# A change to a kernel

A Trainium2 kernel in Tile. Each change is traced through the code before it is run; then its result is given, and at the end why.

## The inputs

From the reference program:

~~~python
D_MODEL = 2048
BATCH = 1
SEQ = 256
DEPTH = 1
CHUNK = 64
N_MEM = 256
HG_WIDTH = D_MODEL // 2
HG_KDIM = 128
HG_HEADS = HG_WIDTH // HG_KDIM
HG_VDIM = HG_WIDTH // HG_HEADS
LRU_WIDTH = D_MODEL // 2
LRU_BLOCKS = 8
LRU_BLOCK = LRU_WIDTH // LRU_BLOCKS
CONV_WIDTH = 4
LRU_C = 8.0
XA_HEADS = 4
XA_HEAD_DIM = D_MODEL // XA_HEADS
D_FF = 256 * ((8 * D_MODEL // 3 + 255) // 256)
N_BRANCH = 2
IN_COLS = 4 * HG_WIDTH + 2 * LRU_WIDTH + N_BRANCH * D_MODEL
EPS = 1e-6
kernel_name = 'hybrid_hgrn2_rglru_gated_merge_macaron'
~~~

The reference program's inputs, by name, type and shape:

~~~text
x: float32 [1, 256, 2048]
mem: float32 [1, 256, 2048]
ffn1_norm: float32 [1, 2048]
ffn1_w_up: float32 [1, 2048, 11264]
ffn1_w_down: float32 [1, 5632, 2048]
mix_norm: float32 [1, 2048]
w_in: float32 [1, 2048, 10240]
b_gate: float32 [1, 2, 2048]
hgrn_lb_logits: float32 [2, 1024]
hgrn_norm: float32 [1, 1024]
conv_w: float32 [1, 4, 1024]
conv_b: float32 [1, 1024]
lru_wa: float32 [1, 8, 128, 128]
lru_ba: float32 [1, 1024]
lru_wx: float32 [1, 8, 128, 128]
lru_bx: float32 [1, 1024]
lru_lambda: float32 [1, 1024]
w_branch_a: float32 [1, 1024, 2048]
w_branch_b: float32 [1, 1024, 2048]
w_out: float32 [1, 2048, 2048]
xattn_norm: float32 [1, 2048]
mem_norm: float32 [1, 2048]
xattn_wq: float32 [1, 2048, 2048]
xattn_wkv: float32 [1, 2048, 4096]
xattn_wo: float32 [1, 2048, 2048]
ffn2_norm: float32 [1, 2048]
ffn2_w_up: float32 [1, 2048, 11264]
ffn2_w_down: float32 [1, 5632, 2048]
final_norm: float32 [2048]
~~~

## The kernel

This version passes the check below. Parts that the changes do not touch are left out, as marked.

~~~python
from contextlib import ExitStack, contextmanager
from itertools import count
import concourse.bass as bass
import concourse.tile as tile
from concourse import mybir
from concourse._compat import with_exitstack
F32 = mybir.dt.float32
F32R = mybir.dt.float32r
ACT = mybir.ActivationFunctionType
ALU = mybir.AluOpType
P = 128
T = 256
D = 2048
KT = D // P
DFF = 5632
FT = DFF // P
NG = DFF // 512
EPS = 1e-6
HEADS = 4
HD = D // HEADS
LEVELS = [1, 2, 4, 8, 16, 32, 64]
BACC = {"dynamic_dma_scratch_size": 1024}
VEC = {}
_at = 0
for _name, _n in [
    ("ffn1_norm", 16), ("mix_norm", 16), ("xattn_norm", 16), ("mem_norm", 16),
    ("ffn2_norm", 16), ("hgrn_norm", 8), ("lb0", 8), ("lb1", 8), ("lam", 8), ("conv_w", 32),
    ("conv_b", 8), ("ba", 8), ("bx", 8),
    ("ident", P), ("masks", 32 + 16 * 5),
]:
    VEC[_name] = (_at, _n)
    _at += _n
NVEC = _at
PAD = 16
def ffn_order(every=False):
    out = [(("mixed" if p > 5 else "fast") if every else "plain", 0, p) for p in range(8)]
    down = [("down", 0, 1, c, 0) for c in range(4)]
    for g in range(1, NG):
        if every:
            out += [("fast", g, p) for p in (1, 3, 4, 0, 2, 5, 6, 7)]
        elif g < 3:
            out += [(("mixed", "fast")[p % 2], g, p) for p in (0, 1, 2, 3, 5, 4, 7, 6)]
        else:
            out += [("mixed" if p == 0 or g == 3 and p == 6 else "fast", g, p)
                    for p in ((1, 3, 0, 4, 2, 6, 5, 7) if g == 3 else (1, 3, 4, 0, 2, 5, 6, 7))]
        if g > 2 and g % 2:
            down = [("down", g - 2, 2, c, b) for c in range(4) for b in (g - 2, g - 1)]
        n = 2 if g < 3 else 4
        out, down = out + down[:n], down[n:]
    return out + [("down", NG - 2, 2, c, b) for c in range(4) for b in (NG - 2, NG - 1)]
def adds(name, e):
    return name == "ffn1" and e[0] == "fast" and e[1] > 3 and e[2] in (3, 4, 5, 6)
def sums_ready(name, e):
    made = () if e[1] < 3 else (0, 5, 7) if e[1] % 2 else (0, 3, 5, 7)
    return name == "ffn2" and e[0] == "fast" and e[2] not in made
@with_exitstack
def block_kernel(ctx: ExitStack, tc: tile.TileContext, xT, xin, memT, vec, gfin, bgate, lruw, wu1, wd1, win, wv,
                 wg, wab, wout, wq, wk, wvm, wo, wu2, wd2, out_):
    nc = tc.nc
    pe, dve, act, sp = nc.tensor, nc.vector, nc.scalar, nc.sync
    def pool(name, bufs, **kw):
        return ctx.enter_context(tc.tile_pool(name=name, bufs=bufs, **kw))
    const = pool("const", 1)
    rawp = pool("raw", 3)
    hp = pool("h", 3)
    lp = pool("l", 3)
    slots = pool("slots", 22)
    small = pool("small", 2)
    psum = pool("psum", 8, space=bass.MemoryType.PSUM)
    kept = pool("kept", 1, space=bass.MemoryType.DRAM)
    scoped = {}
    @contextmanager
    def scope(**pools):
        with ExitStack() as inner:
            for name, bufs in pools.items():
                scoped[name] = inner.enter_context(tc.tile_pool(name=name, bufs=bufs, reuse_waits="tile"))
            yield
            for name in pools:
                del scoped[name]
    def slot(dt=F32, name="slot"):
        return slots.tile([P, 1024], dt, name=name, tag="slot")
    def t1(name="t1"):
        return scoped["tmp"].tile([P, T], F32, name=name, tag="t1")
    def bank(name="acc"):
        return psum.tile([P, 512], F32, name=name, tag="acc")
    vt = const.tile([P, NVEC], F32, name="vt")
    small_n = VEC["ident"][0]
    act.dma_start(vt[:, :small_n], vec[:, :small_n])
    def col(name, i=0, n=1):
        a = VEC[name][0] + i
        return vt[:, a:a + n]
    ones = const.tile([P, P], F32, name="ones")
    dve.memset(ones, 1.0)
    warm = bank("warm")
    for _ in range(16):
        pe.matmul(warm[:, :P], ones, ones, start=True, stop=True)
    eps = const.tile([P, 1], F32, name="eps")
    act.activation(eps, ones[:, :1], ACT.Copy, scale=EPS)
    xt = [const.tile([P, 4 * T], F32, name=f"x{q}") for q in range(4)]
    x = [xt[k // 4][:, (k % 4) * T:(k % 4 + 1) * T] for k in range(KT)]
    ident = col("ident", 0, P)
    done = {}
    def split(h, l, raw):
        done["high"] = act.activation(h, raw, ACT.Copy).ins
        done["low"] = dve.tensor_tensor(out=l, in0=raw, in1=h.bitcast(F32), op=ALU.subtract).ins
    def split_tiles():
        return hp.tile([P, 2048], F32R, name="h", tag="h"), lp.tile([P, 2048], F32R, name="l", tag="l")
    plan, ahead, made_ahead = [], [], []
    orders = {"ffn1": ffn_order(), "ffn2": ffn_order(every=True)}
    def plan_ffn(name, wu, wd):
        for e in orders[name]:
            src = wd[e[4], e[3]] if e[0] == "down" else wu[e[1], e[2]]
            kind = "fast" if e[0] == "fast" else "added" if e[:2] == ("mixed", 3) else "plain"
            if e[0] == "down" and 0 < e[4] < NG - 1 and e[4] % 2 == 0 and e[3] % 2:
                kind = "added"
            if adds(name, e):
                kind = "fast added"
            if sums_ready(name, e):
                kind = "ready"
                t = kept.tile([P, 2048], F32, name=f"t{e[1]}_{e[2]}")
                made_ahead.append((src, t))
                src = src, t
            plan.append(((name,) + e, src, kind))
    def plan_columns(name, w, which):
        plan.extend(((name, i), w[i], "plain") for i in which)
    def plan_rows(name, w, g):
        plan.extend(((name, g, kq), w[g, kq], "plain") for kq in range(w.shape[1]))
    plan_ffn("ffn1", wu1, wd1)
    first_middle = len(plan)
    for hf in range(2):
# ... lines 131 to 146 left out
    plan_ffn("ffn2", wu2, wd2)
    head, rest = [], {}
    def make_ahead(src, to):
        t = scoped["prep"].tile([P, 2048], F32, name="prep", tag="prep")
        nc.gpsimd.dma_start(t, src)
        yield
        b = [t[:, i * 512:(i + 1) * 512] for i in range(4)]
        with tc.issue_after(done["low"]):
            for o, x, y in ((1, 0, 1), (0, 0, 2), (2, 2, 1), (3, 3, 2)):
                dve.tensor_tensor(out=b[o], in0=b[x], in1=b[y], op=ALU.subtract)
        nc.gpsimd.dma_start(to, t)
        yield
    under_way = []
    def beside(i):
        if under_way and (i >= under_way[0][0] or "prep" not in scoped):
            next(under_way.pop(0)[1])
        if made_ahead and "prep" in scoped and i >= turn[0] and i < first_second - 4:
            turn[0] = i + (3 + len(made_ahead) % 2 if "scores" in scoped else 3 if len(made_ahead) % 3 else 2)
            steps = make_ahead(*made_ahead.pop(0))
            next(steps)
            under_way.append((i + (2 if "scores" in scoped else 3), steps))
    turn = [first_middle + 2]
    planned = count()
    in_turn = ExitStack()
    def weights(*key):
        while plan and len(ahead) < 2:
            i = next(planned)
            k, src, kind = plan.pop(0)
            if i == 0:
                in_turn.enter_context(tc.manual_schedule(engines={sp.engine, act.engine, dve.engine}))
            if i < len(head):
                head[i]()
            if plan and plan[0][2] == "added":
                begun.append(begin_added(plan[0][1]))
            ahead.append((k, prepare(src, kind, 4 if i < 4 else 1)))
            if i in rest:
                rest[i]()
            beside(i)
            if i == 7:
                in_turn.close()
        k, w = ahead.pop(0)
        assert k == key, (k, key)
        return w
    begun = []
    loads = count()
    def raw_tile():
        if "raw2" in scoped and next(loads) % 5 > 2:
            return scoped["raw2"].tile([P, 2048], F32, name="raw2", tag="raw2")
        return rawp.tile([P, 2048], F32, name="raw", tag="raw")
    def begin_added(src):
        raw = raw_tile()
        l = lp.tile([P, 2048], F32R, name="l", tag="l")
        sp.dma_start(raw, src)
        act.activation(l, raw, ACT.Copy, scale=-1.0)
        nc.gpsimd.dma_start(l, src, accum_op=ALU.add)
        return raw, l
    def prepare(src, kind, cuts=1):
        if kind == "added":
            raw, l = begun.pop(0)
            h = hp.tile([P, 2048], F32R, name="h", tag="h")
            done["high"] = act.activation(h, raw, ACT.Copy).ins
            return h, l
        raw = raw_tile()
        n = 2048 // cuts
        if kind == "plain":
            h, l = split_tiles()
            for a in range(0, 2048, n):
                sp.dma_start(raw[:, a:a + n], src[:, a:a + n])
                split(h[:, a:a + n], l[:, a:a + n], raw[:, a:a + n])
            return h, l
        if kind == "ready":
            src, t = src
            sp.dma_start(raw[:, 512:], src[:, 512:])
            td = raw_tile()
            sp.dma_start(td, t)
        else:
            sp.dma_start(raw, src)
            if "raw2" in scoped:
                td = raw_tile()
            else:
                td = scoped["wide"].tile([P, 2048], F32, name="td", tag="wide")
            two = [v[:, a:a + 1024].rearrange("p (i n) -> p i n", i=2) for v, a in ((td, 0), (raw, 512))]
            dve.tensor_tensor(out=two[0], in0=raw[:, None, :512].broadcast_to([P, 2, 512]), in1=two[1],
                              op=ALU.subtract)
            dve.tensor_tensor(out=td[:, 1024:1536], in0=raw[:, 1024:1536], in1=td[:, :512], op=ALU.subtract)
            dve.tensor_tensor(out=td[:, 1536:], in0=raw[:, 1536:], in1=td[:, 1024:1536], op=ALU.subtract)
        h, l = split_tiles()
        if kind != "fast added":
            split(h[:, 512:], l[:, 512:], raw[:, 512:])
        else:
            act.activation(l[:, 512:], raw[:, 512:], ACT.Copy, scale=-1.0)
            nc.gpsimd.dma_start(l[:, 512:], src[:, 512:], accum_op=ALU.add)
            done["high"] = act.activation(h[:, 512:], raw[:, 512:], ACT.Copy).ins
        th = hp.tile([P, 2048], F32R, name="h", tag="h")
        if "wide" in scoped:
            tl = scoped["wide"].tile([P, 2048], F32R, name="tl", tag="wide")
        else:
            tl = lp.tile([P, 2048], F32R, name="tl", tag="l")
        for a in (0, 1024):
            split(th[:, a:a + 1024], tl[:, a:a + 1024], td[:, a:a + 1024])
        return (h, l), (th, tl)
    def product(xs, *ws, late=()):
        accs = [bank() for _ in ws]
        def part(acc, w, ks):
            h, l = w
            for k in ks:
                pe.matmul(acc, h[:, k * P:(k + 1) * P], xs[k], start=k == 0, stop=False)
            flush(late)
            for k in ks:
                done["product"] = pe.matmul(acc[:, :T], l[:, k * P:(k + 1) * P], xs[k][:, :T], start=False,
                                            stop=k == KT - 1).ins
        parts = [range(KT)] if len(ws) == 1 else [range(KT - 4), range(KT - 4, KT)]
        for ks in parts:
            for acc, w in zip(accs, ws):
                part(acc, w, ks)
        return accs
    def two_ahead(xs, name, i, at, late=()):
        if i == at:
            both = product(xs, weights(name, i), weights(name, i + 1), late=late)
            two_ahead.next = both[1]
            return both[0]
        return two_ahead.next if i == at + 1 else product(xs, weights(name, i))[0]
    def rows_product(accs, xs, w, k0, first, last):
        terms = [(xs[k0 + j], t, j) for j in range(4) for t in range(2)]
        h, l = ([v[:, j * 512:(j + 1) * 512] for j in range(4)] for v in w)
        for x, t, j in terms:
            pe.matmul(accs[t], x[:, t * P:][:, :P], h[j], start=first and j == 0, stop=False)
            pe.matmul(accs[t], x[:, T + t * P:][:, :P], h[j], start=False, stop=False)
        for x, t, j in terms:
            done["product"] = pe.matmul(accs[t], x[:, t * P:][:, :P], l[j], start=False, stop=last and j == 3).ins
    def flush(late):
        while late:
            late.pop(0)()
    def summed(acc, out=None, by=None):
        lo = t1("lo")
        act.activation(lo, acc[:, T:], ACT.Copy)
        out = t1("sum") if out is None else out
        dve.tensor_tensor(out=out, in0=acc[:, :T], in1=lo, op=ALU.add)
        if by is not None:
            dve.tensor_tensor(out=out, in0=out, in1=by, op=ALU.mult)
        return out
    class Operands:
        def __init__(self):
            self.tiles = []
            self.cur = None
        def new(self):
            if len(self.tiles) % 2 == 0:
                self.cur = slot(F32R, "ops")
            t = self.cur[:, (len(self.tiles) % 2) * 512:][:, :512]
            self.tiles.append(t)
            return t
        def add(self, src, gain=None):
            t = self.new()
            if gain is None:
                act.activation(t[:, :T], src, ACT.Copy)
                dve.tensor_tensor(out=t[:, T:], in0=src, in1=t[:, :T].bitcast(F32), op=ALU.subtract)
            else:
                act.activation(t[:, :T], src, ACT.Copy, scale=gain)
                dve.scalar_tensor_tensor(out=t[:, T:], in0=src, scalar=gain, in1=t[:, :T].bitcast(F32),
                                         op0=ALU.mult, op1=ALU.subtract)
            return t
        def add_two(self, acc):
            a = self.new()
            self.new()
            ov = self.cur.rearrange("p (z s c) -> p z s c", z=2, s=2)
            av = acc.rearrange("p (z c) -> p z c", z=2)
            act.activation(ov[:, :, 0], av, ACT.Copy)
            dve.tensor_tensor(out=ov[:, :, 1], in0=av, in1=ov[:, :, 0].bitcast(F32), op=ALU.subtract)
    class Squares:
        def __init__(self):
            self.ss = None
        def add(self, src):
            if self.ss is None:
                self.ss = small.tile([P, T], F32, name="ss", tag="ss", bufs=1)
                act.activation(self.ss, src, ACT.Square)
            else:
                s = t1("sq")
                act.activation(s, src, ACT.Square)
                dve.tensor_tensor(out=self.ss, in0=self.ss, in1=s, op=ALU.add)
        def rstd(self):
            acc = bank()
            pe.matmul(acc[:, :T], ones, self.ss, start=True, stop=True)
            std = t1("std")
            act.activation(std, acc[:, :T], ACT.Sqrt, bias=eps, scale=1.0 / D)
            r = small.tile([P, T], F32, name="rstd", tag="rstd", bufs=2)
            dve.reciprocal(out=r, in_=std)
            return r
        def rstd_tokens(self):
            acc = bank()
            for t in range(2):
                pe.matmul(acc[:, t:t + 1], self.ss[:, t * P:(t + 1) * P], ones[:, :1], start=True, stop=True)
            std = small.tile([P, 2], F32, name="stdt", tag="stdt")
            act.activation(std, acc[:, :2], ACT.Sqrt, bias=eps, scale=1.0 / D)
            r = small.tile([P, 2], F32, name="rtok", tag="rtok")
            dve.reciprocal(out=r, in_=std)
            return r
    FFN1_POOLS = dict(wide=3, hd=1, xd=2)
    FFN2_POOLS = dict(wide=2, raw2=2, hid=1, hd=1)
    class TokenSquares:
        def __init__(self):
            self.ss = small.tile([P, 8 + PAD], F32, name="sst", tag="sst")[:, :8]
        def add(self, c, ts=range(2)):
            for t in ts:
                name = "hd" if "hd" in scoped else "tmp2"
                junk = scoped[name].tile([P, 512], F32, name="junk", tag=name)
                act.activation(junk, xt[c][:, t * 512:(t + 1) * 512], ACT.Square,
                               accum_out=self.ss[:, t * 4 + c:t * 4 + c + 1])
        def rstd_tokens(self, ts=range(2)):
            std = small.tile([P, 2], F32, name="stdt", tag="stdt")
            r = small.tile([P, 2], F32, name="rtok", tag="rtok")
            a, n = ts[0], len(ts)
            s, q = std[:, a:a + n], r[:, a:a + n]
            dve.tensor_reduce(out=s, in_=self.ss[:, 4 * a:4 * (a + n)].rearrange("p (t c) -> p t c", t=n),
                              axis=mybir.AxisListType.X, op=ALU.add)
            act.activation(s, s, ACT.Sqrt, bias=eps, scale=1.0 / D)
            dve.reciprocal(out=q, in_=s)
            return r
    def root_ready(x):
        root = small.tile([P, 1], F32, name="root", tag="root")
        act.activation(root, x[:, :1], ACT.Abs)
        act.activation(root, root, ACT.Sqrt)
    def by_feature(r):
        diag = t1("diag")
        for t in range(2):
            dve.tensor_scalar(out=diag[:, t * P:(t + 1) * P], in0=ident, scalar1=r[:, t:t + 1], scalar2=None,
                              op0=ALU.mult)
        acc = bank()
        pe.matmul(acc[:, :T], ones, diag, start=True, stop=True)
        o = small.tile([P, T], F32, name="rstd", tag="rstd", bufs=2)
        act.activation(o, acc[:, :T], ACT.Copy)
        return o
    def turned(tile, which=range(2)):
        accs = [bank() for _ in which]
        for y, acc in zip(which, accs):
            for z in range(2):
                for t in range(2):
                    pe.transpose(acc[:, z * T + t * P:][:, :P], tile[:, t * 512 + (2 * y + z) * P:][:, :P], ident)
        return accs
    def normed(ops, c, gain):
        accs = turned(xt[c])
        for m in range(4):
            ops.add(accs[m // 2][:, m % 2 * T:][:, :T], col(gain, 4 * c + m))
    BOTH = [2, 4, 6]
    xd = []
    def operand_pairs(src, gain, q, xg, out, every=False):
        for a in src:
            i = len(out)
            g = xg[:, i * 512:(i + 1) * 512]
            for z in range(2):
                act.activation(g[:, z * T:][:, :T], a[:, z * T:(z + 1) * T], ACT.Copy,
                               scale=col(gain, 4 * q + 2 * i + z))
            h, l = slot(F32R, "xh"), slot(F32R, "xl")
            split(h[:, :512], l[:, :512], g)
            less = None if i else (h[:, 512:768], l[:, 512:768])
            if every:
                less = None
                if q == 3:
                    if not i:
                        xd.append(slot(F32R, "xd"))
                    less = [xd[-1][:, a:a + 256] for a in (512 * i, 512 * i + 256)]
            elif 2 * q + i in BOTH:
                n = 512 * (BOTH.index(2 * q + i) % 2)
                if not n:
                    xd.append(scoped["xd"].tile([P, 1024], F32R, name="xd", tag="xd"))
                less = [xd[-1][:, a:a + 256] for a in (n, n + 256)]
            out.append(((h, l), less))
        def sums(which=((0, "less"), (0, "sums"), (1, "less"), (1, "sums"))):
            s = slot(name="xs")
            for i, ((h, l), less) in enumerate(out):
                a = [xg[:, i * 512 + j * P:][:, :P] for j in range(4)]
                def made(h, l, n, at, terms):
                    o = [s[:, at + j * P:][:, :P] for j in range(n)]
                    for j, (x, y, op) in enumerate(terms(o)):
                        dve.tensor_tensor(out=o[j], in0=x, in1=y, op=op)
                    split(h, l, s[:, at:at + n * P])
                if less and (i, "less") in which:
                    made(*less, 2, 0, lambda o: ((a[0], a[1], ALU.subtract), (a[2], a[3], ALU.subtract)))
                if (every or i or 2 * q in BOTH) and (i, "sums") in which:
                    if not every and not i and len(which) > 1:
                        s = slot(name="xs")
                    made(h[:, 512:], l[:, 512:], 4, 512 * i,
                         lambda o: ((a[1], a[3], ALU.add), (o[0], a[0], ALU.subtract),
                                    (a[1], a[0], ALU.subtract), (a[2], o[1], ALU.subtract)))
        return sums
    held = []
    def three(products, last=0, hold=False):
        for acc, (ah, al), (bh, bl), start, _ in products:
            pe.matmul(acc, ah, bh, start=start, stop=False)
            pe.matmul(acc, al, bh, start=False, stop=False)
        for acc, (ah, al), (bh, bl), _, stop in held + products[last:] + ([] if hold else products[:last]):
            pe.matmul(acc, ah, bl, start=False, stop=stop)
        held[:] = products[:last] if hold else []
    def part(pair, i, n):
        return [v[:, i * n:(i + 1) * n] for v in pair]
    PRODUCTS = {
        "fast": [(0, 1, 0), (2, 3, 1), (7, 2, 2), (4, 4, 3), (6, 5, 4), (5, 6, 5), (3, 7, 6)],
        "ready": [(0, 1, 0), (2, 3, 1), (7, 2, 2), (4, 5, 3), (6, 4, 4), (5, 6, 5), (3, 7, 6)],
        "mixed": [(0, 1, 1), (2, 3, 1), (1, 1, 6), (3, 3, 6), (1, 0, 3), (3, 2, 3), (-1, 0, 2), (-2, 2, 2)],
        "plain": [(0, 0, 1), (1, 0, 2), (0, 1, 0), (1, 1, 3), (2, 2, 1), (3, 2, 2), (2, 3, 0), (3, 3, 3)],
    }
    def ffn(name, pairs, sq, then, begin=(), sums=()):
        order = orders[name]
        uses = {}
        for e in order:
            if e[0] != "down":
                for i, (_, _, n) in enumerate(PRODUCTS[e[0]]):
                    uses.setdefault((e[1], n), []).append((e[2], i))
        hids, accs = {}, {}
        late = []
        rstd = None
        def activate(sg, gate, up, t):
            act.activation(sg, gate, ACT.Silu, scale=rstd[:, t:t + 1])
            dve.scalar_tensor_tensor(out=sg, in0=up, scalar=rstd[:, t:t + 1], in1=sg, op0=ALU.mult, op1=ALU.mult)
        def turn(g, hid):
            for y in range(2):
                acc = bank()
                for z in range(2):
                    for t in range(2):
                        pe.transpose(acc[:, z * T + t * P:][:, :P], hid[t][:, (2 * y + z) * P:][:, :P], ident)
                o = slot(F32R, "hidop")
                ov = o.rearrange("p (z s c) -> p z s c", z=2, s=2)
                av = acc.rearrange("p (z c) -> p z c", z=2)
                act.activation(ov[:, :, 0], av, ACT.Copy)
                dve.tensor_tensor(out=ov[:, :, 1], in0=av, in1=ov[:, :, 0].bitcast(F32), op=ALU.subtract)
                hids[2 * g + y] = o
        def tick():
            for i in range(len(late)):
                n, f = late.pop(0)
                if n > 1:
                    late.append((n - 1, f))
                else:
                    f()
        for at, e in enumerate(order):
# ... lines 480 to 482 left out
            if kind != "down":
# ... lines 484 to 496 left out
                if ends or last:
                    if ends or kind == "plain":
                        if "hid" in scoped:
                            ev = [scoped[n].tile([P, 1024], F32, name=n, tag=n) for n in ("hid", "hd")]
                            e0, e3, e1, e2 = (v[:, i:i + 512] for v in ev for i in (0, 512))
                        else:
                            ev = scoped["wide"].tile([P, 2048], F32, name="ev", tag="wide")
# ... lines 504 to 511 left out
                if last:
                    if kind == "plain":
                        activate(e0, accs[0], accs[1], 0)
                        activate(e3, accs[3], accs[2], 1)
# ... lines 516 to 523 left out
            else:
                first, n, c, block = e[1:]
                if block == first:
                    accs["down"] = [bank(), bank()]
                for t in range(2):
                    products = []
                    for k in range(4):
                        a = hids[2 * block + k // 2][:, k % 2 * 512:][:, :512]
                        products.append((accs["down"][t], (a[:, t * P:][:, :P], a[:, T + t * P:][:, :P]),
                                         part(w, k, 512), block == first and k == 0, block == first + n - 1 and k == 3))
                    three(products)
                    if block == first + n - 1:
                        o = xt[c][:, t * 512:(t + 1) * 512]
                        done["residual"] = dve.scalar_tensor_tensor(out=o, in0=accs["down"][t], scalar=0.5, in1=o,
                                                                    op0=ALU.mult, op1=ALU.add).ins
                        if block == NG - 1:
                            then(c, t)
# ... lines 541 to 544 left out
            tick()
    pairs1, sq1 = [], TokenSquares()
    xq, sums1 = {}, []
    def head_x(p):
        q = p // 2
        if p % 2 == 0:
            xq[q] = slot(name="xf"), slot(name="xg"), []
        src, xg, out = xq[q]
        a = p % 2 * 512
        sp.dma_start(src[:, a:a + 512], xT[:, p * 512:(p + 1) * 512])
        sums = operand_pairs([src[:, a:a + 512]], "ffn1_norm", q, xg, out)
        if p % 2:
            sums1.append(sums)
        pairs1.append(out[-1])
    def head_residual(i):
        for c in (2 * i, 2 * i + 1):
            for t in range(2):
                sp.dma_start(xt[c][:, t * 512:(t + 1) * 512], xin[t * P:(t + 1) * P, c * 512:(c + 1) * 512])
            sq1.add(c)
        if i:
            sp.dma_start(vt[:, small_n:NVEC], vec[:, small_n:])
    head += [lambda p=p: head_x(p) for p in range(8)]
    for i in range(2):
        rest[4 + i] = lambda i=i: head_residual(i)
    for q, i in enumerate((3, 7, 8, 9)):
        rest[i] = lambda q=q: sums1[q](((0, "less"), (1, "sums")))
    def late_sums(q):
        with tc.issue_after(done["low"]):
            sums1[q](((0, "sums"),))
    for q, i in ((1, 16), (2, 17), (3, 26)):
        rest[i] = lambda q=q: late_sums(q)
    par = const.tile([P, 96], F32, name="par")
    lb, oml, c8, nc8 = (par[:, i * 8:(i + 1) * 8] for i in range(4))
    w = [par[:, 32 + i * 8:40 + i * 8] for i in range(8)]
    def parameters():
        l0, l1, lam = col("lb0", 0, 8), col("lb1", 0, 8), col("lam", 0, 8)
        dve.tensor_tensor(out=w[0], in0=l0, in1=l1, op=ALU.max)
        dve.tensor_tensor(out=w[1], in0=l0, in1=w[0], op=ALU.subtract)
        dve.tensor_tensor(out=w[2], in0=l1, in1=w[0], op=ALU.subtract)
        act.activation(w[1], w[1], ACT.Exp)
        act.activation(w[2], w[2], ACT.Exp)
        dve.tensor_tensor(out=w[2], in0=w[1], in1=w[2], op=ALU.add)
        dve.reciprocal(out=w[2], in_=w[2])
        dve.tensor_tensor(out=lb, in0=w[1], in1=w[2], op=ALU.mult)
        dve.tensor_scalar(out=oml, in0=lb, scalar1=-1.0, scalar2=1.0, op0=ALU.mult, op1=ALU.add)
        act.activation(w[3], lam, ACT.Abs)
        act.activation(w[3], w[3], ACT.Exp, scale=-1.0)
        dve.tensor_scalar(out=w[4], in0=w[3], scalar1=2.0, scalar2=None, op0=ALU.add)
        dve.reciprocal(out=w[4], in_=w[4])
        dve.tensor_tensor(out=w[4], in0=w[3], in1=w[4], op=ALU.mult)
        dve.tensor_tensor(out=w[5], in0=w[4], in1=w[4], op=ALU.mult)
        dve.tensor_scalar(out=w[6], in0=w[5], scalar1=1.0 / 19, scalar2=None, op0=ALU.mult)
        for k in range(8, 0, -1):
            dve.scalar_tensor_tensor(out=w[6], in0=w[6], scalar=1.0 / (2 * k + 1), in1=w[5],
                                     op0=ALU.add, op1=ALU.mult)
        dve.scalar_tensor_tensor(out=w[6], in0=w[6], scalar=1.0, in1=w[4], op0=ALU.add, op1=ALU.mult)
        dve.tensor_scalar(out=w[7], in0=lam, scalar1=0.0, scalar2=None, op0=ALU.min)
        dve.scalar_tensor_tensor(out=w[7], in0=w[6], scalar=-2.0, in1=w[7], op0=ALU.mult, op1=ALU.add)
        dve.tensor_scalar(out=c8, in0=w[7], scalar1=8.0, scalar2=None, op0=ALU.mult)
        dve.tensor_scalar(out=nc8, in0=w[7], scalar1=-8.0, scalar2=None, op0=ALU.mult)
    xs2, sq2 = Operands(), TokenSquares()
    late2 = []
    def to_mix(c, t):
# ... lines 608 to 610 left out
        if c == 0:
            with tc.issue_after(done["residual"]):
                parameters()
        if c == 2:
            root_ready(xt[c])
        if c < 3:
            normed(xs2, c, "mix_norm")
        else:
            late2.append(lambda: normed(xs2, c, "mix_norm"))
    with scope(**FFN1_POOLS):
        ffn("ffn1", pairs1, sq1, to_mix)
    middle = ExitStack()
    middle.enter_context(scope(tmp=8, tmp2=2))
    parts = middle.enter_context(ExitStack())
    parts.enter_context(scope(scores=1, extra=2, prep=1))
    xs = xs2.tiles
    side = []
    def pump(n):
        while n > 0 and side:
            try:
                with tc.issue_after(done["product"]):
                    n -= n if next(side[0]) else 1
            except StopIteration:
                side.pop(0)
    def heads(t):
        return t.rearrange("p (h t) -> p h t", h=4)
    Q, F, G, XB, GB = ({} for _ in range(5))
    v = [scoped["extra"].tile([P, 1024], F32, name=f"v{t}", tag="extra") for t in range(2)]
    rs = {}
    def proj(i):
        acc = two_ahead(xs, "in", i, 8, late2)
        if not rs:
            rs["t"] = sq2.rstd_tokens()
            rs["f"] = by_feature(rs["t"])
        return acc
    def unit_silu(to, base, i):
        hf, h = divmod(i, 4)
        if h == 0:
            to[hf] = slot(name="silu")
        s = summed(proj(base + i), by=rs["f"])
        o = heads(to[hf])[:, h]
        act.activation(o, s, ACT.Sigmoid)
        dve.tensor_tensor(out=o, in0=o, in1=s, op=ALU.mult)
    def unit_f(i):
        hf, h = divmod(i, 4)
        if h == 0:
            F[hf] = slot(name="f")
        s = summed(proj(8 + i), by=rs["f"])
        o = heads(F[hf])[:, h]
        act.activation(s, s, ACT.Sigmoid)
        dve.tensor_scalar(out=o, in0=s, scalar1=oml[:, i:i + 1], scalar2=lb[:, i:i + 1], op0=ALU.mult, op1=ALU.add)
    def unit_plain(to, base, i):
        hf, h = divmod(i, 4)
        if h == 0:
            to[hf] = slot(name="plain")
        summed(proj(base + i), out=heads(to[hf])[:, h], by=rs["f"])
    vacc = {}
    def unit_v(g, kq):
        if kq == 0:
            vacc[g] = [bank(), bank()]
        rows_product(vacc[g], xs, weights("v", g, kq), 4 * kq, kq == 0, kq == 3)
        if kq == 3:
            for t in range(2):
                act.activation(v[t][:, g * 512:(g + 1) * 512], vacc[g][t], ACT.Copy, scale=rs["t"][:, t:t + 1])
    gates = {}
    def unit_gate(g, kq):
        if kq == 0:
            vacc["gate", g] = [bank(), bank()]
            if g % 2 == 0:
                vacc["bias"] = slot(name="bgate")
                sp.dma_start(vacc["bias"], bgate[:, g * 512:(g + 2) * 512])
        accs = vacc["gate", g]
        rows_product(accs, xs, weights("gate", g, kq), 4 * kq, kq == 0, kq == 3)
        if kq == 3:
            o = gates[g] = slot(name="gate")
            for t in range(2):
                dve.scalar_tensor_tensor(out=o[:, t * 512:(t + 1) * 512], in0=accs[t], scalar=rs["t"][:, t:t + 1],
                                         in1=vacc["bias"][:, g % 2 * 512:][:, :512], op0=ALU.mult, op1=ALU.add)
            act.activation(o, o, ACT.Sigmoid)
    Y = {}
    S = scoped["scores"].tile([P, 3 * 512], F32, name="S", tag="S")
    dve.memset(S[:, :1024], 0.0)
    def hgrn(hf):
# ... lines 694 to 719 left out
        tot, at = f, 0
# ... lines 721 to 755 left out
        acc = bank()
# ... lines 757 to 761 left out
        for pair in range(2):
# ... lines 763 to 777 left out
            std = scoped["tmp2"].tile([P, 512], F32, name="ostd", tag="part")
# ... lines 779 to 789 left out
    def room():
        while under_way:
            next(under_way.pop(0)[1])
        parts.close()
        parts.enter_context(scope(prep=3))
        return
        yield
# ... lines 797 to 810 left out
        for to, wi, bias in ((r, 0, "ba"), (i, 4, "bx")):
# ... lines 812 to 847 left out
    for hf in range(2):
        units += [lambda i=i: unit_plain(XB, 24, i) for i in range(hf * 4, hf * 4 + 4)]
        units += [lambda i=i: unit_plain(GB, 32, i) for i in range(hf * 4, hf * 4 + 4)]
        units += [lambda hf=hf: side.append(lru(hf)) or True]
    for g in range(8):
        if g == 6:
            units += [lambda: side.append(branch_a()) or True]
        units += [lambda g=g, kq=kq: unit_gate(g, kq) for kq in range(4)]
    ys = Operands()
    def branch_a():
        for h in range(8):
            ys.add(heads(Y["a", h // 4])[:, h % 4])
            yield
# ... lines 861 to 868 left out
    def merge(c, accs):
        m = slot(name="merge")
        for t in range(2):
            o = m[:, t * 512:(t + 1) * 512]
            g = [gates[2 * c + b][:, t * 512:(t + 1) * 512] for b in range(2)]
            dve.tensor_tensor(out=o, in0=accs[0][t], in1=g[0], op=ALU.mult)
            dve.tensor_tensor(out=g[1], in0=accs[1][t], in1=g[1], op=ALU.mult)
            dve.tensor_tensor(out=o, in0=o, in1=g[1], op=ALU.add)
        def turn():
            for acc in turned(m):
                merged.add_two(acc)
        late.append(turn)
# ... lines 881 to 889 left out
    def to_residual(c, accs):
        for t in range(2):
            o = xt[c][:, t * 512:(t + 1) * 512]
            dve.tensor_tensor(out=o, in0=accs[t], in1=o, op=ALU.add)
    xs3, sq3 = Operands(), TokenSquares()
    for c in range(4):
        accs = [bank(), bank()]
        for kq in range(4):
            rows_product(accs, merged.tiles, weights("out", c, kq), 4 * kq, kq == 0, kq == 3)
            flush(late)
        to_residual(c, accs)
        if c == 2:
            root_ready(xt[c])
        sq3.add(c)
        late.append(lambda c=c: normed(xs3, c, "xattn_norm"))
    qs = Operands()
    ms, sqm = Operands(), Squares()
    for m in range(KT):
        acc = two_ahead(xs3.tiles, "q", m, 0, late)
        if m == 0:
            rstd = by_feature(sq3.rstd_tokens())
            dve.tensor_scalar(out=rstd, in0=rstd, scalar1=HD ** -0.5, scalar2=None, op0=ALU.mult)
        qs.add(summed(acc, by=rstd))
        for i in range(2 * m, 2 * m + 2) if m < 4 else (m + 4,) if m < 12 else ():
            if i % 4 == 0:
                mt = slot(name="mem")
                sp.dma_start(mt, memT[:, i * T:(i + 4) * T])
            mk = heads(mt)[:, i % 4]
            ms.add(mk, col("mem_norm", i))
            sqm.add(mk)
    ks = Operands()
    for m in range(KT):
        acc = two_ahead(ms.tiles, "k", m, 0)
        if m == 0:
            rmem, rmtok = sqm.rstd(), sqm.rstd_tokens()
        ks.add(summed(acc, by=rmem))
    probs = {}
    def scores(h):
        p = slot(name="p")
        pv = p.rearrange("p (t m) -> p t m", t=4)
        for t in range(2):
            acc = bank()
            for j in range(4):
                d = h * 4 + j
                a, b = t * P, T + t * P
                pe.matmul(acc, qs.tiles[d][:, a:a + P], ks.tiles[d], start=(j == 0), stop=False)
                pe.matmul(acc[:, :T], qs.tiles[d][:, b:b + P], ks.tiles[d][:, :T], start=False, stop=(j == 3))
            s = summed(acc, out=pv[:, t])
            st = small.tile([P, 4], F32, name="st", tag="st", bufs=4)
            dve.tensor_reduce(out=st[:, 0:1], in_=s, axis=mybir.AxisListType.X, op=ALU.max)
            dve.tensor_scalar(out=st[:, 1:2], in0=st[:, 0:1], scalar1=-1.0, scalar2=None, op0=ALU.mult)
            act.activation(s, s, ACT.Exp, bias=st[:, 1:2], accum_out=st[:, 2:3])
            dve.reciprocal(out=st[:, 3:4], in_=st[:, 2:3])
            dve.tensor_scalar(out=s, in0=s, scalar1=st[:, 3:4], scalar2=None, op0=ALU.mult)
            yield
        acc = bank()
        for mt in range(2):
            for t in range(2):
                pe.transpose(acc[:, mt * T + t * P:][:, :P], pv[:, t, mt * P:(mt + 1) * P], ident)
        ps = slot(F32R, "ps")
        psv = ps.rearrange("p (m t) -> p m t", m=2)
        av = acc.rearrange("p (m t) -> p m t", m=2)
        act.activation(psv[:, :, :T], av, ACT.Copy)
        dve.tensor_tensor(out=psv[:, :, T:], in0=av, in1=psv[:, :, :T].bitcast(F32), op=ALU.subtract)
        probs[h] = ps
        yield
    side += [scores(h) for h in range(HEADS)]
    vs = {}
    for g in range(4):
# ... lines 959 to 962 left out
        for t in range(2):
            s = slot(F32R, "vs")
            f = scoped["tmp2"].tile([P, 512], F32, name="vf", tag="part")
            act.activation(f, accs[t], ACT.Copy, scale=rmtok[:, t:t + 1])
            act.activation(s[:, :512], f, ACT.Copy)
            dve.tensor_tensor(out=s[:, 512:], in0=f, in1=s[:, :512].bitcast(F32), op=ALU.subtract)
            vs[g, t] = s
    pump(1 << 30)
    os = Operands()
    for h in range(HEADS):
        for j in range(4):
            acc = bank()
            for t in range(2):
# ... lines 976 to 978 left out
                pe.matmul(acc[:, :T], s[:, 512 + j * P:512 + (j + 1) * P], ps[:, :T], start=False, stop=(t == 1))
            os.add(summed(acc))
    pairs2, sums2, sq4 = [], [], TokenSquares()
    def to_ffn(c):
        out = []
        sums2.append(operand_pairs(turned(xt[c]), "ffn2_norm", c, slot(name="xg"), out, every=True))
        pairs2.extend(out)
        if c < 2:
            sums2.pop(0)()
    out3 = []
    def to_ffn_half(y):
        if not y:
            out3.append(slot(name="xg"))
            out3.append([])
        sums = operand_pairs(turned(xt[3], [y]), "ffn2_norm", 3, *out3, every=True)
        pairs2.append(out3[1][-1])
        if y:
            sums2.extend(lambda n=n: sums(((0, n), (1, n))) for n in ("less", "sums"))
# ... lines 997 to 1032 left out
    def columns(w):
        k, m = w.shape
        return np.ascontiguousarray(w.reshape(k // P, P, m // P, P).transpose(2, 1, 0, 3)).reshape(m // P, P, k)
    def rows(w):
        m = w.shape[1]
        w = w.reshape(-1, 4, P, m // 512, 512).transpose(3, 0, 2, 1, 4)
        return np.ascontiguousarray(w).reshape(m // 512, -1, P, 2048)
    def up(w):
        w = w.reshape(8, 2, P, 2, NG, 512)[:, :, :, ::-1]
        return np.ascontiguousarray(w.transpose(4, 0, 2, 1, 3, 5)).reshape(NG, 8, P, 2048)
    def down(w):
        w = w.reshape(NG, 4, P, 4, 512)
        return np.ascontiguousarray(w.transpose(0, 3, 2, 1, 4)).reshape(NG, 4, P, 2048)
    def by_turns(u, v):
        return np.ascontiguousarray(np.stack([t.reshape(-1, 4, 512) for t in (u, v)], axis=2)).reshape(-1, 2 * D)
    def features(t):
        return np.ascontiguousarray(t[0].T.reshape(KT, P, T).transpose(1, 0, 2)).reshape(P, KT * T)
    def vector(t):
        return t.reshape(-1, P).T
    vec = np.zeros((P, NVEC), np.float32)
    def put(name, t):
        at, n = VEC[name]
        vec[:, at:at + n] = t
# ... lines 1056 to 1085 left out
def kernel(**inputs):
# ... lines 1087 to 1091 left out
    args = [
        nc.dram_tensor(n, t.shape, mybir.dt.from_np(t.dtype), kind="ExternalInput").ap() for n, t in arrays.items()
    ]
    args.append(nc.dram_tensor("out", (T, D), F32, kind="ExternalOutput").ap())
# ... lines 1096 to 1099 left out
def unlayout(o):
    return o.reshape(1, T, D)
~~~

## The check

Each version is built for the chip and then run in the instruction-level simulator with its race detector on. The run must end, and the outputs must be finite and agree with the reference within bounds. A version can fail by a data race, a semaphore race, a deadlock, NaN or inf, wrong values, a read of memory that it has not written, or a refusal by the build. The simulator fills memory that was never written with NaN and refuses most reads of bytes that still belong to an earlier tile. Tile gives a tile its slot at its first write; tiles of one tag take their slots in the order in which the code first writes them, while other ready work may be reordered; a deadlock over slots is found when the kernel is built. The race detector takes semaphore waits and drains, with what follows from them, as order. Queue order serves between TensorE's matmuls and transposes, except in the row-tile case below; on another engine it does not order a compute instruction's write after an earlier compute instruction's read, whatever the distance. It also counts as data races, when nothing orders them, two engines on one PSUM bank and 32-partition quadrant, reads included; two matmuls from different row tiles of one tiling mode into one bank and quadrant; and two Pool instructions in which different Q7 cores both read or both write the same 16 partitions, the cores being counted from each operand's start partition. A wait on an engine's compute instruction covers its earlier compute instructions. Most reads of SBUF or PSUM bytes last written under another tensor's name are refused, padding included.

## Change 1, to the kernel above

~~~diff
--- before.py
+++ after.py
@@ -32,24 +32,37 @@
     _at += _n
 NVEC = _at
 PAD = 16
+FIRST = [
+    "p0 p1 p2 p3 p4 p5 p6 p7",
+    "m0 f1 m2 f3 f5 m4 f7 m6",
+    "m0 f1 m2 f3 f5 m4 f7 m6",
+    "f1 f3 M0 f4 f2 M6 f5 f7",
+    "f1 a3 f0 a4 f2 a5 a6 f7",
+    "f1 a3 f0 a4 f2 a5 a6 f7",
+    "f1 a3 f0 a4 f2 a5 a6 f7",
+    "f1 a3 f0 a4 f2 a5 a6 f7",
+    "f1 a3 f0 a4 f2 a5 a6 f7",
+    "f1 a3 f0 a4 f2 a5 a6 f7",
+    "f1 a3 f0 a4 f2 a5 a6 f7",
+]
+KINDS = {"p": "plain", "m": "mixed", "M": "mixed", "f": "fast", "a": "fast"}
+def first(g):
+    return [(KINDS[e[0]], g, int(e[1])) for e in FIRST[g].split()]
 def ffn_order(every=False):
-    out = [(("mixed" if p > 5 else "fast") if every else "plain", 0, p) for p in range(8)]
+    out = [("mixed" if p > 5 else "fast", 0, p) for p in range(8)] if every else first(0)
     down = [("down", 0, 1, c, 0) for c in range(4)]
     for g in range(1, NG):
         if every:
             out += [("fast", g, p) for p in (1, 3, 4, 0, 2, 5, 6, 7)]
-        elif g < 3:
-            out += [(("mixed", "fast")[p % 2], g, p) for p in (0, 1, 2, 3, 5, 4, 7, 6)]
         else:
-            out += [("mixed" if p == 0 or g == 3 and p == 6 else "fast", g, p)
-                    for p in ((1, 3, 0, 4, 2, 6, 5, 7) if g == 3 else (1, 3, 4, 0, 2, 5, 6, 7))]
+            out += first(g)
         if g > 2 and g % 2:
             down = [("down", g - 2, 2, c, b) for c in range(4) for b in (g - 2, g - 1)]
         n = 2 if g < 3 else 4
         out, down = out + down[:n], down[n:]
     return out + [("down", NG - 2, 2, c, b) for c in range(4) for b in (NG - 2, NG - 1)]
 def adds(name, e):
-    return name == "ffn1" and e[0] == "fast" and e[1] > 3 and e[2] in (3, 4, 5, 6)
+    return name == "ffn1" and e[0] == "fast" and f"a{e[2]}" in FIRST[e[1]]
 def sums_ready(name, e):
     made = () if e[1] < 3 else (0, 5, 7) if e[1] % 2 else (0, 3, 5, 7)
     return name == "ffn2" and e[0] == "fast" and e[2] not in made
@@ -110,7 +123,7 @@
     def plan_ffn(name, wu, wd):
         for e in orders[name]:
             src = wd[e[4], e[3]] if e[0] == "down" else wu[e[1], e[2]]
-            kind = "fast" if e[0] == "fast" else "added" if e[:2] == ("mixed", 3) else "plain"
+            kind = "fast" if e[0] == "fast" else "added" if name == "ffn1" and e[0] == "mixed" and f"M{e[2]}" in FIRST[e[1]] else "plain"
             if e[0] == "down" and 0 < e[4] < NG - 1 and e[4] % 2 == 0 and e[3] % 2:
                 kind = "added"
             if adds(name, e):
@@ -192,6 +205,8 @@
     def raw_tile():
         if "raw2" in scoped and next(loads) % 5 > 2:
             return scoped["raw2"].tile([P, 2048], F32, name="raw2", tag="raw2")
+        if "raw1" in scoped and next(loads) % 4 == 3:
+            return scoped["raw1"].tile([P, 2048], F32, name="raw1", tag="raw1")
         return rawp.tile([P, 2048], F32, name="raw", tag="raw")
     def begin_added(src):
         raw = raw_tile()
@@ -317,7 +332,7 @@
             self.ss = None
         def add(self, src):
             if self.ss is None:
-                self.ss = small.tile([P, T], F32, name="ss", tag="ss", bufs=1)
+                self.ss = scoped["norms"].tile([P, T], F32, name="ss", tag="ss", bufs=1)
                 act.activation(self.ss, src, ACT.Square)
             else:
                 s = t1("sq")
@@ -328,7 +343,7 @@
             pe.matmul(acc[:, :T], ones, self.ss, start=True, stop=True)
             std = t1("std")
             act.activation(std, acc[:, :T], ACT.Sqrt, bias=eps, scale=1.0 / D)
-            r = small.tile([P, T], F32, name="rstd", tag="rstd", bufs=2)
+            r = scoped["norms"].tile([P, T], F32, name="rstd", tag="rstd")
             dve.reciprocal(out=r, in_=std)
             return r
         def rstd_tokens(self):
@@ -340,7 +355,7 @@
             r = small.tile([P, 2], F32, name="rtok", tag="rtok")
             dve.reciprocal(out=r, in_=std)
             return r
-    FFN1_POOLS = dict(wide=3, hd=1, xd=2)
+    FFN1_POOLS = dict(wide=3, hd=1, xd=2, raw1=1)
     FFN2_POOLS = dict(wide=2, raw2=2, hid=1, hd=1)
     class TokenSquares:
         def __init__(self):
@@ -372,7 +387,7 @@
                               op0=ALU.mult)
         acc = bank()
         pe.matmul(acc[:, :T], ones, diag, start=True, stop=True)
-        o = small.tile([P, T], F32, name="rstd", tag="rstd", bufs=2)
+        o = scoped["norms"].tile([P, T], F32, name="rstd", tag="rstd")
         act.activation(o, acc[:, :T], ACT.Copy)
         return o
     def turned(tile, which=range(2)):
@@ -386,7 +401,7 @@
         accs = turned(xt[c])
         for m in range(4):
             ops.add(accs[m // 2][:, m % 2 * T:][:, :T], col(gain, 4 * c + m))
-    BOTH = [2, 4, 6]
+    BOTH = [0, 2, 4, 6]
     xd = []
     def operand_pairs(src, gain, q, xg, out, every=False):
         for a in src:
@@ -573,6 +588,17 @@
             sums1[q](((0, "sums"),))
     for q, i in ((1, 16), (2, 17), (3, 26)):
         rest[i] = lambda q=q: late_sums(q)
+    def first_sums():
+        (h, l), _ = pairs1[0]
+        s = slot(name="xs")
+        a, o = ([s[:, n + j * P:][:, :P] for j in range(4)] for n in (0, 512))
+        with tc.issue_after(done["low"]):
+            dve.tensor_tensor(out=s[:, :512], in0=h[:, :512].bitcast(F32), in1=l[:, :512].bitcast(F32), op=ALU.add)
+            for j, (x, y, op) in enumerate(((a[1], a[3], ALU.add), (o[0], a[0], ALU.subtract),
+                                            (a[1], a[0], ALU.subtract), (a[2], o[1], ALU.subtract))):
+                dve.tensor_tensor(out=o[j], in0=x, in1=y, op=op)
+            split(h[:, 512:], l[:, 512:], s[:, 512:])
+    rest[33] = first_sums
     par = const.tile([P, 96], F32, name="par")
     lb, oml, c8, nc8 = (par[:, i * 8:(i + 1) * 8] for i in range(4))
     w = [par[:, 32 + i * 8:40 + i * 8] for i in range(8)]
@@ -620,9 +646,9 @@
     with scope(**FFN1_POOLS):
         ffn("ffn1", pairs1, sq1, to_mix)
     middle = ExitStack()
-    middle.enter_context(scope(tmp=8, tmp2=2))
+    middle.enter_context(scope(tmp=6, tmp2=1, norms=2))
     parts = middle.enter_context(ExitStack())
-    parts.enter_context(scope(scores=1, extra=2, prep=1))
+    parts.enter_context(scope(scores=1, extra=2, prep=2))
     xs = xs2.tiles
     side = []
     def pump(n):
@@ -907,9 +933,9 @@
     for m in range(KT):
         acc = two_ahead(xs3.tiles, "q", m, 0, late)
         if m == 0:
-            rstd = by_feature(sq3.rstd_tokens())
-            dve.tensor_scalar(out=rstd, in0=rstd, scalar1=HD ** -0.5, scalar2=None, op0=ALU.mult)
-        qs.add(summed(acc, by=rstd))
+            rtok = sq3.rstd_tokens()
+            dve.tensor_scalar(out=rtok, in0=rtok, scalar1=HD ** -0.5, scalar2=None, op0=ALU.mult)
+        qs.add(summed(acc))
         for i in range(2 * m, 2 * m + 2) if m < 4 else (m + 4,) if m < 12 else ():
             if i % 4 == 0:
                 mt = slot(name="mem")
@@ -922,7 +948,7 @@
         acc = two_ahead(ms.tiles, "k", m, 0)
         if m == 0:
             rmem, rmtok = sqm.rstd(), sqm.rstd_tokens()
-        ks.add(summed(acc, by=rmem))
+        ks.add(summed(acc))
     probs = {}
     def scores(h):
         p = slot(name="p")
@@ -934,11 +960,12 @@
                 a, b = t * P, T + t * P
                 pe.matmul(acc, qs.tiles[d][:, a:a + P], ks.tiles[d], start=(j == 0), stop=False)
                 pe.matmul(acc[:, :T], qs.tiles[d][:, b:b + P], ks.tiles[d][:, :T], start=False, stop=(j == 3))
-            s = summed(acc, out=pv[:, t])
+            s = summed(acc, out=pv[:, t], by=rmem)
             st = small.tile([P, 4], F32, name="st", tag="st", bufs=4)
             dve.tensor_reduce(out=st[:, 0:1], in_=s, axis=mybir.AxisListType.X, op=ALU.max)
-            dve.tensor_scalar(out=st[:, 1:2], in0=st[:, 0:1], scalar1=-1.0, scalar2=None, op0=ALU.mult)
-            act.activation(s, s, ACT.Exp, bias=st[:, 1:2], accum_out=st[:, 2:3])
+            r = rtok[:, t:t + 1]
+            dve.tensor_scalar(out=st[:, 1:2], in0=st[:, 0:1], scalar1=r, scalar2=-1.0, op0=ALU.mult, op1=ALU.mult)
+            act.activation(s, s, ACT.Exp, bias=st[:, 1:2], scale=r, accum_out=st[:, 2:3])
             dve.reciprocal(out=st[:, 3:4], in_=st[:, 2:3])
             dve.tensor_scalar(out=s, in0=s, scalar1=st[:, 3:4], scalar2=None, op0=ALU.mult)
             yield
~~~

### Trace

1. Hunks in order.
   - `FIRST`, `KINDS` and `first(g)` replace the ffn1 order expressions.
   - `adds` and the `"added"` test read `FIRST`.
   - `raw_tile` gains pool `raw1` and draws on `loads` in ffn1.
   - `Squares` and `by_feature` take `ss` and `rstd` from a new scoped pool `norms`.
   - `FFN1_POOLS` gains `raw1=1`.
   - `BOTH` gains 0, which moves pair 0's `less` into `xd`.
   - `rest[33] = first_sums` writes `h[:, 512:]` and `l[:, 512:]` of pair 0.
   - The middle scope becomes `tmp=6, tmp2=1, norms=2`, then `prep=2`.
   - q and k lose their factors. `scores` multiplies by `rmem` and passes `rtok` as a scale.

2. Does the table reproduce the old order? Old g=1,2 is p in (0,1,2,3,5,4,7,6), even mixed: m0 f1 m2 f3 f5 m4 f7 m6, the same. Old g=3 is f1 f3 m0 f4 f2 m6 f5 f7, the same, and both `M` entries stay `"added"`. Old g>3 is f1 f3 f4 m0 f2 f5 f6 f7; the new row is f1 a3 f0 a4 f2 a5 a6 f7. Pieces 3,4,5,6 are still `"fast added"`. The table has 11 rows for NG = 5632/512 = 11. ffn2's mixed entries are excluded by `name == "ffn1"`. The one real difference is that p=0 becomes fast from g=4 on, so pair 0 needs x blocks 4 to 7 there.

3. Who writes those blocks, and when? Plan indices: g0 is 0-7, g1 8-15, downs 16-17, g2 18-25, downs 26-27, g3 28-35, downs 36-39, g4 from 40. The first f0 is index 42. `if i in rest: rest[i]()` runs `first_sums` at 33, so the writes are traced before the matmuls of 42, and Tile orders them by RAW. The terms equal `made`'s: a1+a3, o0-a0, a1-a0, a2-o1. The source is `h[:, :512]` plus `l[:, :512]`, bitcast to F32. Since `l` was formed as raw minus `h`, the sum restores `xg` to about the split's precision. Values hold.

4. Does `first_sums` overwrite a live `less`? Pair 0's `less` used to be `h[:, 512:768]`, and M0 at index 30 reads it. With `BOTH = [0, 2, 4, 6]`, pair 0 has position 0, so a new `xd` tile at column 0; pair 2 gets column 512 of that tile; pair 4 a second tile at 0; pair 6 its column 512. That is two tiles for `xd=2`, each 1024 columns wide. `rest[3]` fills pair 0's part through `(0, "less")`. `(0, "sums")` is not in that call, so the newly true `2 * q in BOTH` adds nothing. The upper half of pair 0 is free until index 33.

5. Can the `xs` slot at 33 starve the 22 slots? Pairs hold 16. Hidden operands of g0 end with downs 26-27. g1 and g2 hold 4. Pair sums at 26 have finished with their `xg`. That is 20, and `xs` makes 21. g3's two come after index 35: 16 + 6 = 22, with `xs` released after its split, which depends only on pair 0's finished tiles. `issue_after(done["low"])` ties the DVE work to an already traced subtract, so no edge points forward. Slots do not close a cycle here.

6. Does the rotation over raw buffers hold? In ffn1 counts 0,1,2 use `raw` and 3 uses `raw1`: four buffers in turn. Each raw is read by its own `prepare`, or, from `begin_added`, by the next one. Middle weights prefetched at the end of ffn1 are plain and read raw at once, so a closing `raw1` has its readers traced already. In ffn2 `next(loads) % 5 > 2` now starts at another phase; three `raw` and two `raw2` still rotate over five. Extra `fast` entries use `wide` as the successive fast pieces of old g>3 did: `td`, `tl`, then the next pair, in traced order.

7. Space, in bytes. vt 408 columns: 1632; ones 512; eps padded 32; x 16384; par 384: 18944. raw, h and l: 3 x 24576 = 73728. Slots 90112. The small leftovers shown come to about 512. Sum 183296, plus 1024 DMA scratch by `BACC`. The Trainium skill's SBUF page gives 224 KiB active per partition, 229376, leaving about 45056. FFN1: 24576 + 2048 + 8192 + 8192 = 43008. Middle before `room`: tmp 6144, tmp2 with tags `tmp2` and `part` 4096, norms 1024 + 2 x 1024 = 3072, scores 6144, extra 8192, prep 16384: 44032. After `room`: 13312 + 24576 = 37888. ffn2: 16384 + 16384 + 4096 + 4096 = 40960. All fit, the middle by about 1 KiB; hidden lines could add tags to `extra`.

8. Is `norms` open wherever it is read? `Squares` is used for `sqm`, `by_feature` in `proj`, both in the middle scope. `by_feature` takes `t1` from `scoped["tmp"]`, opened by the same call as `norms`. Tag `rstd` now holds two tiles, `rs["f"]` and `rmem`, for two buffers; `ss` has one user.

9. Is the attention algebra equal? Score rows are query tokens on partitions, columns memory tokens. `rmem` is [P, 256], equal down the partitions, so `by=rmem` on `pv[:, t]` scales column m correctly. `rtok[:, t:t+1]` is the per-query factor including HD^-0.5. It is positive, so the row maximum commutes with it: the bias is -r max and Exp takes r s + bias, at most about 0. The old softmax follows.

10. Operand legality. The activation now has pointer bias and pointer scale; the ScalarE page states both may be [128,1] operands, each costing time only. The `tensor_scalar` mixes pointer scalar1 with immediate scalar2; the VectorE page allows a scalar to be either, with its dtype rule binding only two pointers. DVE in-place scaling of `rtok` precedes its reads by RAW.

11. Does `rtok` stay alive with `bufs=2`? Users in order: ffn1, `rs["t"]`, `rtok`, `rmtok`, then ffn2. `rtok` replaces ffn1's tile, and `rmtok` replaces `rs["t"]`, which the gates finished with. ffn2's replaces `rtok` after `pump(1 << 30)` has traced every score. Order is consistent.

12. Do `tmp=6` and `tmp2=1` block? `summed` needs two `t1` tiles, `by_feature` one. `vf` in "part" is read and released before the next `t`. `junk` has no reader. `hgrn` and `lru` are partly left out, so how many they hold at once is unseen; nothing printed holds more than the new counts.

13. `prep=2` gives `make_ahead` a second buffer; `room` drains `under_way` before closing it. No harm.

14. Weighing: no printed line gives a fault. The residual risk is the unseen use of `t1` and "part" (deadlock), then the tight middle space. The riskiest new access is `split(h[:, 512:], l[:, 512:], ...)` over pair 0's former `less`; `BOTH = [0, 2, 4, 6]` closes it by moving `less` to `xd`, and index 33 precedes 42. The version is expected to pass.

Verdict before the run: it passes the check (chance of passing: 80 in 100).

### Result

The version passed the check. It also gave the right result on a Trainium2 chip.

## Why change 1 passed

A near version deadlocked:

~~~text
DeadlockException: Deadlock detected!
Tile xs_876 (needed by I-877, InstTensorTensor from kernel.py::421) is waiting for a slot of tag 'slot' of pool 'slots' (bufs=22); all of that tag's slots are held by hidop_657, hidop_665, xg_178, xg_253, xg_358, xg_460, xh_182, xh_205, xh_257, xh_303, xh_362, xh_412, xh_464, xh_501, xl_183, xl_206, xl_258, xl_304, xl_363, xl_413, xl_465, xl_502.
Tile acc_1058 (needed by I-1069, InstMatmult from kernel.py::435) is waiting for a slot of tag 'acc' (without tag= or offset=, a tile's tag is its name) of pool 'psum' (bufs=8); all of that tag's slots are held by acc_1006, acc_1007, acc_1008, acc_1009, acc_1034, acc_1042, acc_1056, acc_1057.
[cut]
~~~

From that version to this one (the hunks that bear on the fault; 13 others are left out):

~~~diff
--- before.py
+++ after.py
@@ -573,6 +587,17 @@
         with tc.issue_after(done["low"]):
             sums1[q](((0, "sums"),))
-    for q, i in ((1, 16), (2, 17), (3, 26), (0, 33)):
+    for q, i in ((1, 16), (2, 17), (3, 26)):
         rest[i] = lambda q=q: late_sums(q)
+    def first_sums():
+        (h, l), _ = pairs1[0]
+        s = slot(name="xs")
+        a, o = ([s[:, n + j * P:][:, :P] for j in range(4)] for n in (0, 512))
+        with tc.issue_after(done["low"]):
+            dve.tensor_tensor(out=s[:, :512], in0=h[:, :512].bitcast(F32), in1=l[:, :512].bitcast(F32), op=ALU.add)
+            for j, (x, y, op) in enumerate(((a[1], a[3], ALU.add), (o[0], a[0], ALU.subtract),
+                                            (a[1], a[0], ALU.subtract), (a[2], o[1], ALU.subtract))):
+                dve.tensor_tensor(out=o[j], in0=x, in1=y, op=op)
+            split(h[:, 512:], l[:, 512:], s[:, 512:])
+    rest[33] = first_sums
     par = const.tile([P, 96], F32, name="par")
     lb, oml, c8, nc8 = (par[:, i * 8:(i + 1) * 8] for i in range(4))
~~~

The weak place is the `"slot"` tag with 22 buffers. Fast pieces of pair 0 need its sums, and the near version made them with `sums1[0]` through `late_sums` at plan index 33. That closure reads `xg`, so pair set 0's `xg` had to keep its slot until then.

The message lists the holders: two `hidop`, four `xg`, eight `xh`, eight `xl`, 22 in all, while `xs_876` waits. As all four `xg` are still held, the waiting tile is likely the sums of q=1 at index 16. The message does not name the index. The first `xg`, likely `xg_178`, cannot be released before index 33, which comes after the blocked step. The `acc_1058` wait is likely a consequence.

In the passing version the last use of that `xg` is `sums1[0]` with `((0, "less"), (1, "sums"))` at index 3. `first_sums` rebuilds the values from `h[:, :512].bitcast(F32)` plus `l[:, :512].bitcast(F32)`. At the same point 21 slots are held and the `xs` tile takes the 22nd. By the message's rule, a tile waits until a slot of its tag is free.

`BOTH = [0, 2, 4, 6]` keeps pair 0's `less` out of the overwritten half, but the near version must have 0 in that list too, though its line is not printed: without it `late_sums(0)` makes no sums and reads no `xg`.

The trace in hindsight. The forecast was right, but the deciding reason was only half reached. Step 5 counted slots around index 33, where `xs` makes 21. A tight point is likely index 16: 16 pair tiles, two `hidop` and three `xg` are 21, and `xs` makes 22. Index 26 is likely as full, with four `hidop` and one `xg`. Step 3 noted that the source is `h` plus `l`, but not that this frees `xg`. Step 14 called the write to `h[:, 512:]` the riskiest access; the near run failed on slots instead.

Step 2 is false in "The one real difference is that p=0 becomes fast": from g=4 on, pieces 0 and 4 also change places (`f4 m0` to `f0 a4`).

Step 12 rested on left-out `hgrn` and `lru`, and step 7 noted hidden tags; the pass settles both doubts.

To carry over. When a late step is added to a kernel with a full slot tag, find the last reader of each input tile and count slots at every first write before that step, not only at the step itself.
